# A change to a kernel

A Trainium2 kernel in raw Bass. Each change is traced through the code before it is run; then its result is given, and at the end why.

## The inputs

From the reference program:

~~~python
D_MODEL = 1024
BATCH = 1
SEQ = 1024
DEPTH = 1
DEC_BATCH = 8
DEC_SEQ = 1
PAST_LEN = 2048
PAGE_SIZE = 128
MIX_W = D_MODEL
ATTN_W = MIX_W // 2
POOL_W = MIX_W - ATTN_W
HEAD_DIM = 64
N_HEADS = ATTN_W // (2 * HEAD_DIM)
V_DIM = 2 * HEAD_DIM
IN_COLS = 3 * ATTN_W + POOL_W
POOL_WINDOWS = (2, 4, 8, 16)
N_POOL_GROUPS = len(POOL_WINDOWS)
POOL_GW = POOL_W // N_POOL_GROUPS
POOL_BUF = max(POOL_WINDOWS) - 1
ROPE_THETA = 10000.0
Q_BLOCK = 128
N_EXPERTS = 64
TOP_K = 8
N_EXPERT_GROUPS = 8
TOPK_GROUPS = 4
EXPERT_DIM = 256
SHARED_DIM = 256
ROUTED_SCALE = 2.5
MOE_BLOCK = 128
EPS = 1e-6
kernel_name = "hybrid_diffattn_pool_moe_step"
~~~

The reference program's inputs, by name, type and shape:

~~~text
x_prompt: float32 [1, 1024, 1024]
x_sample: float32 [8, 1, 1024]
c_prompt: float32 [1, 1024]
c_sample: float32 [8, 1024]
cache_k: float32 [1, 160, 128, 4, 128]
cache_v: float32 [1, 160, 128, 4, 128]
state_pool: float32 [1, 8, 15, 512]
page_table: int32 [8, 16]
ada_w: float32 [1, 1024, 6144]
ada_b: float32 [1, 6144]
pre_mix_g: float32 [1, 1024]
post_mix_g: float32 [1, 1024]
pre_ffn_g: float32 [1, 1024]
post_ffn_g: float32 [1, 1024]
w_in: float32 [1, 1024, 2048]
w_out: float32 [1, 1024, 1024]
lambda_q1: float32 [1, 64]
lambda_k1: float32 [1, 64]
lambda_q2: float32 [1, 64]
lambda_k2: float32 [1, 64]
subln_g: float32 [1, 128]
pool_w: float32 [1, 4, 128, 128]
pool_scale: float32 [1, 512]
router_w: float32 [1, 1024, 64]
router_bias: float32 [1, 64]
expert_w_gate: float32 [1, 64, 1024, 256]
expert_w_up: float32 [1, 64, 1024, 256]
expert_w_down: float32 [1, 64, 256, 1024]
shared_w_gate: float32 [1, 1024, 256]
shared_w_up: float32 [1, 1024, 256]
shared_w_down: float32 [1, 256, 1024]
~~~

## The kernel

This version passes the check below. Parts that the changes do not touch are left out, as marked.

~~~python
import math
from contextlib import ExitStack, contextmanager
import numpy as np
import concourse.bass as bass
from concourse import mybir
F32 = mybir.dt.float32
F32R = mybir.dt.float32r
I32 = mybir.dt.int32
U32 = mybir.dt.uint32
ALU = mybir.AluOpType
ACT = mybir.ActivationFunctionType
AX_X = mybir.AxisListType.X
RED = bass.bass_isa.ReduceOp
P = 128
# ... lines 15 to 31 left out
TOPK = 8
# ... lines 33 to 40 left out
PAIRS = NE // 2
MAIN = 3 * PAIRS
OVER = NTOK * TOPK // P
NBLK = MAIN + OVER
# ... lines 45 to 48 left out
NWIN = 3
MODS = 6
CAPS = [224] * 4 + [208] * 8 + [192] * 8 + [176] * 8 + [160] * 4 + [P] * PAIRS
def constants():
# ... lines 53 to 92 left out
    put("iota_p", np.tile(np.arange(NBLK), (P, 1)))
# ... lines 94 to 133 left out
def build(nc, ins, outs):
# ... lines 135 to 140 left out
    with ctx:
        ctx.enter_context(nc.allow_non_contiguous_dma(reason="small tables"))
        base = nc.sbuf_base + (-nc.sbuf_base) % 64
        def place(name, kb, shape, dt=F32):
            return nc.alloc_sbuf_tensor_at(name, shape, dt, offset=base + int(kb * 1024))
# ... lines 146 to 157 left out
        ps = ctx.enter_context(nc.psum_tensor("ps", [P, 8, 512], F32))
# ... lines 159 to 177 left out
        def c(name, rows=P):
# ... lines 179 to 265 left out
        with nc.Block() as block:
            @block.sync
            def _(sp):
# ... lines 269 to 285 left out
                def load_keys(first, end):
                    for p in range(first, min(end, NS * NPG)):
# ... lines 288 to 293 left out
                        keys, = addressed(sp, ck[bass.ds(page, 1)].rearrange("o p d -> p (o d)"))
# ... lines 295 to 374 left out
            def _(act):
# ... lines 376 to 384 left out
                def hT_copy(n, rows):
# ... lines 386 to 388 left out
                    act.activation((hT if n else hTs)[:, :, :], ps[:, 0:2, :].rearrange("p b (k t) -> p (b k) t", t=P)[:, :, 0:rows],
                                   ACT.Copy).then_inc(hT_here, 1)
                def z_v(n):
# ... lines 392 to 396 left out
                    act.activation(zb[n % 2][:, :], ps[:, 4, :], ACT.Copy).then_inc(z_here, 1)
                    act.wait_ge(v_proj, n)
                    act.activation(v_all[:, n - 1, :], ps[:, 5, :], ACT.Copy).then_inc(v_here, 1)
                def dT_copy(n, rows):
                    act.wait_ge(pool_mm, n + 1)
                    wait(act, y_mm, n)
                    act.activation(dT[:, :, 0:rows], ps[:, 6, :].rearrange("p (g t) -> p g t", t=P)[:, :, 0:rows],
                                   ACT.Copy).then_inc(dT_here, 1)
                def ada_copy(n, bank):
# ... lines 406 to 411 left out
                    act.activation(ae[:, n % 2, :], ps[0:AROWS, bank, 0:P], ACT.Copy).then_inc(ada_here, 1)
                def qkT_copy(n):
                    act.wait_ge(qk_tr, n)
                    wait(act, qT_out, 16 * (n - 1))
                    act.activation(qTs[:, :, :], ps[:, 0, :].rearrange("p (h t) -> p h t", t=P), ACT.Copy, scale=HD ** -0.5)
                    act.activation(kT[:, :, (n - 1) * P:n * P], ps[:, 1, :].rearrange("p (h t) -> p h t", t=P),
                                   ACT.Copy).then_inc(qkT_here, 1)
# ... lines 419 to 436 left out
                act.activation(cT[:, :, 0:NS + 1], ps[:, 0, 0:KC * (NS + 1)].rearrange("p (k n) -> p k n", k=KC),
                               ACT.Copy).then_inc(cT_here, 1)
# ... lines 439 to 443 left out
                for m in (A1, B1):
                    act.activation(mods[:, m, :], ps[:, 2 * m:2 * m + 2, :].rearrange("p b n -> p (b n)"), ACT.Copy
# ... lines 446 to 450 left out
                act.activation(samp[:, :, :], ps[0:32 * 3 + NS, 7, :].rearrange("p (a c) -> p a c", c=P), ACT.Copy
# ... lines 452 to 825 left out
        with nc.Block() as block:
            @block.sync
            def _(sp):
# ... lines 829 to 852 left out
                def load_values(p):
                    page = sp.value_load(tbl[0:1, p:p + 1], min_val=0, max_val=cache_v.shape[1] - 1)
                    vals, = addressed(sp, cv[bass.ds(page, 1)].rearrange("o p d -> p (o d)"))
# ... lines 856 to 950 left out
            def _(act):
# ... lines 952 to 960 left out
                def turned(s):
# ... lines 962 to 965 left out
                    act.activation(wtsT[s % 2][:, 0:i + 1, :], ps[:, 4:6, :].rearrange("p b (k t) -> p (b k) t", t=P)[:, 0:i + 1],
                                   ACT.Copy).then_inc(wt_here, 1)
# ... lines 968 to 973 left out
                def root_o(i):
                    act.wait_ge(o_sq, NH * i + NH)
                    act.activation(so[:, NH:2 * NH], so[:, 0:NH], ACT.Sqrt, bias=c("eps"), scale=1.0 / P).then_inc(o_root, 1)
                def root_m(i):
                    act.wait_ge(m_bias, i + 1)
                    act.activation(s3[:, 3:4], s3[:, 0:1], ACT.Sqrt, bias=s3[:, 2:3], scale=1.0 / D).then_inc(m_root, 1)
                def root_x(i):
                    act.wait_ge(x_bias, i + 1)
                    act.activation(s3[:, 7:8], s3[:, 4:5], ACT.Sqrt, bias=s3[:, 6:7], scale=1.0 / D).then_inc(x_root, 1)
                def round_pooled(i):
# ... lines 984 to 986 left out
                    act.activation(mix_hi[:, NH:, :], mixp[:, :, :], ACT.Copy).then_inc(hi_pool, 1)
                def round_attended(i):
                    act.wait_ge(oT_tr, i + 1)
                    act.activation(mix_hi[:, 0:NH, :], ps[:, 4, :].rearrange("p (h t) -> p h t", t=P), ACT.Copy,
                                   scale=subln[:, 0:1]).then_inc(hi_att, 1)
                def evict_m(i, half):
# ... lines 993 to 996 left out
                    act.activation(m_sb[:, cols], ps[:, 7, :], ACT.Copy).then_inc(m_here, 1)
# ... lines 998 to 1011 left out
                def evict_h2T(i, half, bank):
# ... lines 1013 to 1016 left out
                    act.activation(h2T[:, 4 * half:4 * half + 4, :], ps[:, bank, :].rearrange("p (k t) -> p k t", t=P), ACT.Copy
                                   ).then_inc(h2T_here, 1)
                def logits(i):
                    act.wait_ge(r_mm, i + 1)
                    act.activation(lg[:, i + 1, :], ps[:, 7, 0:NE], ACT.Copy).then_inc(lg_here, 1)
                def decoded(seq):
# ... lines 1023 to 1025 left out
                    act.activation(dec[:, :], ps[0:VROWS, 5 - 2 * (seq % 2), :], ACT.Copy).then_inc(dec_here, 1)
                    act.wait_ge(dec_here, seq + 1)
                    act.dma_start(dec_d[seq, 0:VROWS, :], dec[:, :]).then_inc(dec_out, 16)
                def evict_mS(half):
                    act.wait_ge(mS_mm, half + 1)
                    act.activation(mS[:, 512 * half:512 * half + 512], ps[0:NS, 7, :], ACT.Copy).then_inc(mS_here, 1)
                exponentials(0)
                for s in range(NI):
# ... lines 1034 to 1051 left out
                    if s < W_STEPS:
                        for c8 in (2 * s, 2 * s + 1):
                            act.wait_ge(w_here[c8 // 4], 16)
                            act.activation(w_hi[:, c8, :], w_raw[:, c8, :], ACT.Copy).then_inc(w_hi_made, 1)
                    for seq in closed_in(s):
                        decoded(seq)
                    if k == 0 and i >= 1:
# ... lines 1059 to 1063 left out
                        if i == 7:
                            act.wait_ge(samp_sq, 2)
                            act.activation(sS[0:NS, 3:4], sS[0:NS, 2:3], ACT.Sqrt, bias=c("eps", NS), scale=1.0 / D
                                           ).then_inc(samp_root, 1)
                    if s == 18:
                        act.wait_ge(samp_sq, 1)
                        act.activation(sS[:, 1:2], sS[:, 0:1], ACT.Sqrt, bias=c("eps", NS * NH), scale=1.0 / P).then_inc(samp_root, 1)
# ... lines 1071 to 1080 left out
                    if s == 20:
                        act.wait_ge(mpS_in, 16)
                        act.wait_ge(od_here, 1)
                        act.activation(msh[:, :, :], msr[:, :, :], ACT.Copy).then_inc(msh_made, 1)
# ... lines 1085 to 1089 left out
                act.activation(sS[0:NS, 5:6], sS[0:NS, 4:5], ACT.Sqrt, bias=c("eps", NS), scale=1.0 / D).then_inc(samp_root, 1)
# ... lines 1091 to 1106 left out
                act.activation(h2Ts[:, :, :], ps[:, 5, 0:KC * NS].rearrange("p (k t) -> p k t", t=NS), ACT.Copy).then_inc(h2S_here, 1)
# ... lines 1108 to 1110 left out
                act.activation(lg[0:NS, 0, :], ps[0:NS, 6, 0:NE], ACT.Copy).then_inc(lgS_here, 1)
# ... lines 1112 to 1475 left out
        T9 = NT + 1
# ... lines 1477 to 1487 left out
        top = place("top", 197.25, [P, T9, TOPK])
        dst_k = place("dst_k", 197.75, [P, T9, TOPK])
        wsum = place("wsum", 199.25, [P, 2, T9])
        dst_f = place("dst_f", 199.5, [P, T9 * TOPK])
        dst_i = place("dst_i", 199.8125, [P, T9 * TOPK], I32)
        rows_of = place("rows_of", 187, [P, 3, NE])
        ex = place("ex", 200.75, [NE, 16])
        key_r = place("key_r", 201, [NE, NE])
        cmp_e = place("cmp_e", 201.25, [NE, NE])
        cols_of = place("cols_of", 188, [NE, 3, NE])
        perm = place("perm", 189, [NE, NE])
        over_c = place("over_c", 189.25, [NE, NE])
        sums = place("sums", 154, [P, T9, NE])
        sums_made = sem("sums_made")
        tots = place("tots", 136, [P, T9, NE])
        blk_t = place("blk_t", 202, [P, T9 * TOPK], I32)
# ... lines 1504 to 1511 stand in the diff
        gu5_sb = [place(f"gu5_sb{j}", 190 + 2 * j, [P, 2 * F]) for j in range(2)]
        h5 = [place(f"h5_{j}", 203 + j, [P, F]) for j in range(2)]
        hT5 = [place(f"hT5_{j}", 139 + j, [P, FC, P]) for j in range(2)]
        zeros = place("zeros", 141, [P, D])
        tokb = place("tokb", 205, [P, NBLK], I32)
        raw_gu = [place(f"raw_gu{j}", 41 + 24 * ((j + 1) % RAWS), [P, 2, KC * F]) for j in range(RAWS)]
        raw_dn = [place(f"raw_dn{j}", 57 + 24 * ((j + 1) % RAWS), [P, FC, D]) for j in range(RAWS)]
        gu_in = [sem(f"gu_in{j}", keep=True) for j in range(RAWS)]
        dn_in = [sem(f"dn_in{j}", keep=True) for j in range(RAWS)]
        def rank_of(n):
            return n // 2 if n % 2 == 0 else NE - 1 - n // 2
        def load_gate_up(sp, n):
            e = sp.value_load(tbl[0:1, rank_of(n):rank_of(n) + 1], min_val=0, max_val=NE - 1)
            for h, w in enumerate((ew_gate, ew_up)):
                w_from, = addressed(sp, w[0][bass.ds(e, 1)].rearrange("o (p k) f -> p (o k f)", k=KC))
                sp.dma_start(raw_gu[n % RAWS][:, h, :], w_from).then_inc(gu_in[n % RAWS], 16)
            return e
        def load_down(sp, n, e):
            w_from, = addressed(sp, ew_down[0][bass.ds(e, 1)].rearrange("o (c p) n -> p (o c) n", p=P))
# ... lines 1531 to 1534 left out
        oh_p_made, oh_b_made, oh_b_ids, tok_mm = sem("oh_p_made"), sem("oh_b_made"), sem("oh_b_ids"), sem("tok_mm")
        wd_made, wsum_made, wd_scaled, wd_out = sem("wd_made"), sem("wsum_made"), sem("wd_scaled"), sem("wd_out")
        hx_in = [sem(f"hx_in{j}") for j in range(2)]
        y5_out = [sem(f"y5_out{j}") for j in range(2)]
        gu5, gu5_here, sg5_here, g5_made, h5_made, h5_tr, hT5_here, dn5, y5_here = (
            sem("gu5"), sem("gu5_here"), sem("sg5_here"), sem("g5_made"), sem("h5_made"), sem("h5_tr"), sem("hT5_here"), sem("dn5"), sem("y5_here"))
# ... lines 1541 to 1544 left out
        def route_sp(sp):
# ... lines 1546 to 1554 left out
            for t in range(T9):
                at_row, rows = rows_at(t)
                sp.dma_start(acc_d[1][at_row:at_row + rows, :], zeros[0:rows, :]).then_inc(zeros_out, 16)
                if t >= NWIN:
                    sp.dma_start(acc_d[0][at_row:at_row + rows, :], zeros[0:rows, :]).then_inc(zeros_out, 16)
            for t in range(2, NWIN):
# ... lines 1561 to 1569 left out
            sp.wait_ge(zeros_out, 16 * (2 * T9 - NWIN))
        def route_pool(pool):
# ... lines 1572 to 1590 left out
            for t in range(2, NWIN):
                products(t)
        def route_act(act):
            def gated(t):
# ... lines 1595 to 1598 left out
                act.activation(gu5_sb[t % 2][0:rows, :], ps[0:rows, 4 + t % 2, :], ACT.Copy).then_inc(gu5_here, 1)
                act.wait_ge(gu5_here, t + 1)
                act.activation(sg5[t % 2][0:rows, :], gu5_sb[t % 2][0:rows, 0:F], ACT.Sigmoid).then_inc(sg5_here, 1)
            def turned(t):
                _, rows = rows_at(t)
                act.wait_ge(h5_tr, t + 1)
                if t >= 2:
                    act.wait_ge(dn5, t - 1)
                act.activation(hT5[t % 2][:, :, 0:rows], ps[:, 4 + t % 2, 0:F].rearrange("p (c t) -> p c t", c=FC)[:, :, 0:rows],
                               ACT.Copy).then_inc(hT5_here, 1)
            def evict(t):
                at_row, rows = rows_at(t)
                act.wait_ge(dn5, t + 1)
                if t >= 2:
                    act.wait_ge(y5_out[t % 2], 16 * (t // 2))
                act.activation(y5[t % 2][0:rows, :], ps[0:rows, 6:8, :].rearrange("p b n -> p (b n)"), ACT.Copy
                               ).then_inc(y5_here, 1)
                act.wait_ge(y5_here, t + 1)
# ... lines 1617 to 1636 stand in the diff
                _, rows = rows_at(t)
                pe.wait_ge(hx_in[t % 2], 16 * (t // 2) + 16)
                if t >= 2:
                    pe.wait_ge(hT5_here, t - 1)
                for k in range(KC):
                    last = pe.matmul(ps[0:rows, 4 + t % 2, :].rearrange("p (a f) -> p a f", a=2), hx[t % 2][:, k, 0:rows],
                                     s_gu[:, :, k * F:(k + 1) * F], start=(k == 0), stop=(k == KC - 1))
                last.then_inc(gu5, 1)
            def turn_down(t):
                _, rows = rows_at(t)
                pe.wait_ge(h5_made, t + 1)
                for ch in range(FC):
                    last = pe.transpose(ps[:, 4 + t % 2, ch * P:ch * P + rows], h5[t % 2][0:rows, :].rearrange(
                        "t (p c) -> t c p", c=FC)[:, ch, :], c("ident", rows)[:, 0:rows])
                last.then_inc(h5_tr, 1)
                pe.wait_ge(hT5_here, t + 1)
                if t:
                    pe.wait_ge(y5_here, t)
                for half in range(2):
                    for ch in range(FC):
# ... lines 1657 to 1662 stand in the diff
            pe.wait_ge(mask_made, 1)
            first = ps[:, 0, :].rearrange("p (t e) -> p t e", e=NE)
            pe.matmul(first, c("before"), mask[:, 0:NT, :], start=True, stop=True)
            pe.matmul(ps[:, 1, 0:NE], c("before"), mask[:, NT, :], start=True, stop=False)
            pe.wait_ge(sums_made, 1)
            pe.matmul(first[:, 1:, :], c("ones"), sums[:, 0:NT - 1, :], start=False, stop=True, skip_group_check=True)
            pe.matmul(ps[:, 1, 0:NE], c("ones"), sums[:, NT - 1, :], start=False, stop=True)
            pe.matmul(ps[0:NE, 2, NE:NE + P], sums[:, NT, :], c("ones"), start=True, stop=True)
            pe.matmul(ps[:, 2, 0:NE], c("ones"), sums[:, NT, :], start=True, stop=True).then_inc(rank_mm, 1)
            pe.wait_ge(perm_made, 1)
            pe.matmul(ps[0:1, 3, 0:NE], c("block_id", NE), perm[:, :], start=True, stop=True).then_inc(order_mm, 1)
            pe.wait_ge(cols_made, 1)
            pe.matmul(ps[:, 2, 192:192 + 3 * NE], c("ones", NE), cols_of.rearrange("p a e -> p (a e)"), start=True, stop=True)
            pe.matmul(ps[0:NE, 2, 384:385], c("before", NE)[:, 0:NE], ex[:, 6:7], start=True, stop=True)
# ... lines 1677 to 1694 stand in the diff
                own(ins)
                own.wait()
            dve.wait_ge(rb_in, 16)
            dve.wait_ge(sig_here, 1)
            do(dve.tensor_tensor(sel[:, :, :], sig[:, :, :], rbias[:, :].unsqueeze(1).to_broadcast([P, T9, NE]), ALU.add))
            selg = sel.rearrange("p t (g e) -> p (t g) e", g=EG)
            at_pair = 0
            for d in range(1, EG):
                own(dve.tensor_tensor(pairs[:, :, at_pair:at_pair + EG - d], selg[:, :, 0:EG - d], selg[:, :, d:EG], ALU.add))
                at_pair += EG - d
            own.wait()
            do(dve.tensor_reduce(gsc[:, :], pairs[:, :, :], AX_X, ALU.max))
            gv = gsc[:, :].rearrange("p (t g) -> p t g", g=EG)
# ... lines 1708 to 1754 left out
            own(dve.tensor_scalar(light, rank, PAIRS - 0.5, None, ALU.is_gt))
            do(dve.tensor_scalar(first, rank, -6.0, float(2 * MAIN - 1), ALU.mult, ALU.add))
# ... lines 1757 to 1761 left out
            own(dve.tensor_scalar(shift, first, -float(P), float(MAIN * P), ALU.mult, ALU.add))
# ... lines 1763 to 1766 left out
            own(dve.tensor_scalar(cols_of[:, 2, :], c("before", NE)[:, 0:NE], over, float(P), ALU.mult, ALU.mult))
# ... lines 1768 to 1792 left out
            for t in range(T9):
                if t >= OH:
                    dve.wait_ge(tok_mm, t - OH + 1)
                dve.tensor_tensor(oh_b[t % OH][:, :, :], c("iota_p").unsqueeze(1).to_broadcast([P, TOPK, NBLK]),
                                  dst_b[:, t * TOPK:(t + 1) * TOPK].unsqueeze(2).to_broadcast([P, TOPK, NBLK]),
                                  ALU.is_equal).then_inc(oh_b_made, 1)
                dve.tensor_tensor(oh_p[t % OH][:, :, :], c("iota_p")[:, 0:P].unsqueeze(1).to_broadcast([P, TOPK, P]),
                                  dst_p[:, t * TOPK:(t + 1) * TOPK].unsqueeze(2).to_broadcast([P, TOPK, P]),
                                  ALU.is_equal).then_inc(oh_p_made, 1)
            dve.wait_ge(tok_mm, T9)
            dve.tensor_scalar(tokb[:, :], ps[:, 0, 0:NBLK], float(NTOK), None, ALU.add).then_inc(tok_ready, 1)
# ... lines 1804 to 1810 left out
        yb = [place(f"yb{j}", 17 + 4 * j, [P, D]) for j in range(2)]
        hi_gu = [place(f"hi_gu{j}", 137 + 24 * j, [P, 2, KC * F], F32R) for j in range(2)]
        hi_dn = [place(f"hi_dn{j}", 153 + 24 * j, [P, FC, D], F32R) for j in range(2)]
        lo_gu = [place(f"lo_gu{j}", 41 + 24 * ((j + 1) % RAWS), [P, 2, KC * F], F32R) for j in range(RAWS)]
        lo_dn = [place(f"lo_dn{j}", 57 + 24 * ((j + 1) % RAWS), [P, FC, D], F32R) for j in range(RAWS)]
        TOP = CAPS[0]
        xT_h = place("xT_h", 185, [P, KC * 2 * TOP], F32R)
        xT_l = [place("xT_lh", 33, [P, KC, P], F32R), place("xT_ll", 8.5, [P, KC, P], F32R)]
        hT_h = place("hT_h", 199, [P, FC, 2, TOP], F32R)
        hT_l = place("hT_l", 202.5, [P, FC, 2, P], F32R)
        half2 = place("half2", 2, [P, 2, TOP])
        gu_h = place("gu_h", 3.75, [P, 2, TOP])
        sg_h = place("sg_h", 5.5, [P, TOP])
        sg_l = place("sg_l", 6.375, [P, F])
# ... lines 1825 to 1831 stand in the diff
        sw2_in = sem("sw2_in")
        SH = range(NWIN, T9)
        hx2 = [place(f"hx2_{j}", 65 + 4 * j, [P, KC, P]) for j in range(T9 - NWIN)]
        hx2_in = [sem(f"hx2_in{j}") for j in range(T9 - NWIN)]
        wr_in = [sem(f"wr_in{j}") for j in range(4)]
        wslot_here = sem("wslot_here")
        xg_in = [sem(f"xg_in{j}") for j in range(2)]
        rows_out = [sem(f"rows_out{j}") for j in range(2)]
        x_tr, xT_hi_made, xT_made, gu_mm, sg_here, hb_made, h_tr, hT_hi_made, hT_made, dn_mm, y_here = (
            sem("x_tr"), sem("xT_hi_made"), sem("xT_made"), sem("gu_mm"), sem("sg_here"), sem("hb_made"), sem("h_tr"),
            sem("hT_hi_made"), sem("hT_made"), sem("dn_mm"), sem("y_here"))
        half2_here, sums_h, sgh_here, gated_h = sem("half2_here"), sem("sums_h"), sem("sgh_here"), sem("gated_h")
        hi_made, lo_made, xg_zero, dve4 = sem("hi_made"), sem("lo_made"), sem("xg_zero"), sem("dve4")
# ... lines 1845 to 1852 left out
        def turn_of(n, ch=1):
            return 3 * (n // 2) + (3 if n % 2 else 1 + ch)
        GU_CUTS, CUTS = 4, 6
        HEAVY_FIRST, HEAVY_MID, HEAVY_LATE, LIGHT_FIRST, LIGHT_LATE = range(5)
        def cuts_at(p, stage):
            heavy, light, after = 2 * p, 2 * p + 1, 2 * p + 2
            of = {HEAVY_FIRST: [(light, 0), (light, 1), (light, 2)],
                  HEAVY_MID: [(light, 3), (heavy, 4)],
                  HEAVY_LATE: [(heavy, 5), (light, 4)],
                  LIGHT_FIRST: [(light, 5), (after, 0), (after, 1)],
                  LIGHT_LATE: [(after, 2), (after, 3)]}[stage]
            return [(n, u) for n, u in of if n < NE]
# ... lines 1865 to 1867 left out
        for p in range(PAIRS):
            for stage in range(5):
                for cut in cuts_at(p, stage):
# ... lines 1871 to 1895 left out
        def experts_sp(sp):
            sp.wait_ge(dn5, NWIN)
# ... lines 1898 to 1908 left out
            for t in SH:
                sp.dma_start(hx2[t - NWIN][:, :, :], h2T_d[t].rearrange("p (k t) -> p k t", k=KC)).then_inc(hx2_in[t - NWIN], 16)
# ... lines 1911 to 1914 left out
        def experts_pool(pool):
            def gather(b):
                rows = rows_of_block(b)
                if b >= 2:
                    pool.wait_ge(x_tr, b - 1)
                pool.indirect_dma_start(out=xg[b % 2][0:rows, :], out_offset=None, in_=h2_d[:, :],
                                        in_offset=bass.IndirectOffsetOnAxis(ap=tokb[0:rows, b:b + 1], axis=0),
                                        bounds_check=NTOK - 1, oob_is_err=False).then_inc(xg_in[b % 2], 16)
                if b >= 4:
                    pool.wait_ge(wslot_here, b - 3)
                pool.indirect_dma_start(out=wr[b % 4][0:rows, :], out_offset=None, in_=wd_d[:, :],
                                        in_offset=bass.IndirectOffsetOnAxis(ap=tokb[0:rows, b:b + 1], axis=0),
                                        bounds_check=NTOK - 1, oob_is_err=False).then_inc(wr_in[b % 4], 16)
            def slot_weight(b):
# ... lines 1929 to 1937 stand in the diff
                pool.indirect_dma_start(out=acc_d[b % 2][:, :],
                                        out_offset=bass.IndirectOffsetOnAxis(ap=tokb[0:rows, b:b + 1], axis=0),
                                        in_=yb[b % 2][0:rows, :], in_offset=None, bounds_check=NTOK - 1, oob_is_err=False,
                                        compute_op=ALU.add).then_inc(rows_out[b % 2], 16)
            for j in range(2):
                pool.memset(xg[j][:, :], 0.0).then_inc(xg_zero, 1)
            for j in range(4):
                pool.memset(wr[j][:, :], 0.0).then_inc(xg_zero, 1)
# ... lines 1946 to 1964 stand in the diff
            def round_weights(cuts):
                for n, u in cuts:
                    if u < GU_CUTS:
                        act.wait_ge(gu_in[n % RAWS], 32 * (n // RAWS) + 32)
                        if n >= 2:
                            act.wait_ge(gu_mm, turn_of(n - 2))
                    else:
                        act.wait_ge(dn_in[n % RAWS], 16 * (n // RAWS) + 16)
                        if n >= 2:
                            act.wait_ge(dn_mm, last_block(n - 2) + 1)
                    act.activation(hi_cut(n, u), raw_cut(n, u), ACT.Copy).then_inc(hi_made, 1)
            def round_x(b):
                n = expert_of(b)
                act.wait_ge(x_tr, b + 1)
                if n >= 2:
                    act.wait_ge(gu_mm, turn_of(n - 2))
                act.activation(xT_part(b, 0), turned_x(b), ACT.Copy).then_inc(xT_hi_made, 1)
            def second_halves(p, ch):
                t, cap = 2 * p + ch, cap_of(2 * p)
# ... lines 1984 to 1989 stand in the diff
                act.wait_ge(sums_h, t + 1)
                if t:
                    act.wait_ge(gated_h, t)
                act.activation(sg_h[:, 0:cap], gu_h[:, gate_bank(p) - 2, 0:cap], ACT.Sigmoid).then_inc(sgh_here, 1)
            def round_h_heavy(p, ch):
                t, cap = 2 * p + ch, cap_of(2 * p)
                act.wait_ge(gated_h, t + 1)
                if p:
                    act.wait_ge(dn_mm, last_block(2 * p - 2) + 1)
                act.activation(hT_h[:, ch, 0, 0:cap], gu_h[:, gate_bank(p) - 2, 0:cap], ACT.Copy).then_inc(hT_hi_made, 1)
            def gate_light(p):
                act.wait_ge(gu_mm, turn_of(2 * p + 1))
                if p:
                    act.wait_ge(hb_made, p)
                act.activation(sg_l[:, :], ps[:, gate_bank(p), 0:F], ACT.Sigmoid).then_inc(sg_here, 1)
            def round_h_light(p):
                act.wait_ge(h_tr, p + 1)
                if p:
                    act.wait_ge(dn_mm, last_block(2 * p - 1) + 1)
                act.activation(hT_l[:, :, 0, :], ps[:, gate_bank(p), 0:F].rearrange("p (c t) -> p c t", c=FC), ACT.Copy
                               ).then_inc(hT_hi_made, 1)
            def evict(b):
                rows = rows_of_block(b)
                act.wait_ge(dn_mm, b + 1)
                act.wait_ge(wslot_here, b + 1)
# ... lines 2015 to 2027 stand in the diff
                if p:
                    evict(3 * p - 1)
                round_h_heavy(p, 0)
                round_weights(cuts_at(p, HEAVY_LATE))
                second_halves(p, 1)
                gate_heavy(p, 1)
                if p + 1 < PAIRS:
                    round_x(3 * p + 3)
                round_h_heavy(p, 1)
                round_weights(cuts_at(p, LIGHT_FIRST))
                gate_light(p)
                if p + 1 < PAIRS:
                    round_x(3 * p + 4)
                round_weights(cuts_at(p, LIGHT_LATE))
# ... lines 2042 to 2044 left out
            evict(MAIN - 1)
        def experts_pe(pe):
            def turn_x(b):
                pe.wait_ge(xg_in[b % 2], 16 * (b // 2) + 16)
                if b:
                    pe.wait_ge(xT_made, b)
                for k in range(KC):
                    last = pe.transpose(ps[:, k // 4, (k % 4) * P:(k % 4 + 1) * P],
                                        xg[b % 2].rearrange("t (p k) -> t k p", k=KC)[:, k, :], ident)
                last.then_inc(x_tr, 1)
            def gate_up_heavy(p, ch):
                n, cap = 2 * p, cap_of(2 * p)
                x = xT_heavy(n)
                pe.wait_ge(xT_made, 3 * p + 2)
# ... lines 2059 to 2064 stand in the diff
                        if h == 0 and ch == 0 and k % 2 == 0:
                            pe.wait_ge(lo_made, nth_cut[n, k // 2])
                        cols = slice(k * F + ch * P, k * F + (ch + 1) * P)
                        wh, wl = hi_gu[n % 2][:, h, cols], lo_gu[n % RAWS][:, h, cols]
                        if k < KC - 1:
                            pe.matmul(ps[:, bank, 0:2 * cap], wh, x[:, k, :, :].rearrange("p a t -> p (a t)"),
                                      start=(k == 0), stop=False)
                            pe.matmul(ps[:, bank, 0:cap], wl, x[:, k, 0, :], start=False, stop=False)
                        else:
                            pe.matmul(ps[:, bank, 0:cap], wl, x[:, k, 0, :], start=False, stop=False)
                            last = pe.matmul(ps[:, bank, 0:2 * cap], wh, x[:, k, :, :].rearrange("p a t -> p (a t)"),
                                             start=False, stop=True)
                last.then_inc(gu_mm, 1)
            def gate_up_light(p):
# ... lines 2079 to 2090 left out
            def down(b):
# ... lines 2092 to 2097 left out
                if b >= 2:
                    pe.wait_ge(y_here, b - 1)
                wh, wl = hi_dn[n % 2], lo_dn[n % RAWS]
                for half in range(2):
                    cols = slice(512 * half, 512 * half + 512)
                    for ch in range(FC):
                        for a, w in ((0, wh), (0, wl), (1, wh)):
                            last = pe.matmul(ps[0:rows, 4 + 2 * (b % 2) + half, :], hT[:, ch, a, tok], w[:, ch, cols],
                                             start=(ch == 0 and a == 0 and w is wh), stop=(ch == FC - 1 and a == 1))
                last.then_inc(dn_mm, 1)
            def turn_h(p):
                pe.wait_ge(hb_made, p + 1)
                for ch in range(FC):
                    last = pe.transpose(ps[:, gate_bank(p), ch * P:(ch + 1) * P], hb_l[:, ch * P:(ch + 1) * P], ident)
                last.then_inc(h_tr, 1)
# ... lines 2113 to 2119 stand in the diff
                gate_up_heavy(p, 1)
                if p + 1 < PAIRS:
                    turn_x(3 * p + 3)
                gate_up_light(p)
                if p + 1 < PAIRS:
                    turn_x(3 * p + 4)
                down(3 * p)
                down(3 * p + 1)
                turn_h(p)
            down(MAIN - 1)
        def experts_dve(dve):
            own = Own(dve, dve4)
            def rest_of_weights(cuts):
                for n, u in cuts:
# ... lines 2134 to 2139 stand in the diff
                cap = cap_of(2 * p)
                dve.wait_ge(half2_here, 2 * p + ch + 1)
                if ch:
                    dve.wait_ge(hT_made, turn_of(2 * p, 0))
                elif p:
                    dve.wait_ge(hT_made, turn_of(2 * p - 2, 1))
                dve.tensor_tensor(gu_h[:, :, 0:cap], ps[:, 2:4, 0:cap], half2[:, :, 0:cap], ALU.add).then_inc(sums_h, 1)
            def gated(p, ch):
                t, cap = 2 * p + ch, cap_of(2 * p)
                gate, up = gu_h[:, gate_bank(p) - 2, 0:cap], gu_h[:, 3 - gate_bank(p), 0:cap]
                dve.wait_ge(sgh_here, t + 1)
                own(dve.tensor_tensor(gate, gate, sg_h[:, 0:cap], ALU.mult))
                own.wait()
                dve.tensor_tensor(gate, gate, up, ALU.mult).then_inc(gated_h, 1)
# ... lines 2154 to 2158 left out
            def gated_light(p):
                bank = ps[:, gate_bank(p), :]
                dve.wait_ge(sg_here, p + 1)
                own(dve.tensor_tensor(sg_l[:, :], sg_l[:, :], bank[:, 0:F], ALU.mult))
                own.wait()
                if p:
                    dve.wait_ge(h_tr, p)
                dve.tensor_tensor(hb_l[:, :], sg_l[:, :], bank[:, F:2 * F], ALU.mult).then_inc(hb_made, 1)
            def rest_of_h_light(p):
                dve.wait_ge(hT_hi_made, turn_of(2 * p + 1))
                dve.tensor_tensor(hT_l[:, :, 1, :], ps[:, gate_bank(p), 0:F].rearrange("p (c t) -> p c t", c=FC),
                                  hT_l[:, :, 0, :].bitcast(F32), ALU.subtract).then_inc(hT_made, 1)
            rest_of_x(0)
# ... lines 2172 to 2179 stand in the diff
                rest_of_h_heavy(p, 0)
                rest_of_weights(cuts_at(p, HEAVY_LATE))
                add_halves(p, 1)
                gated(p, 1)
                if p + 1 < PAIRS:
                    rest_of_x(3 * p + 3)
                rest_of_h_heavy(p, 1)
                rest_of_weights(cuts_at(p, LIGHT_FIRST))
                gated_light(p)
                if p + 1 < PAIRS:
                    rest_of_x(3 * p + 4)
                rest_of_weights(cuts_at(p, LIGHT_LATE))
                rest_of_h_light(p)
# ... lines 2193 to 2210 left out
        def blocks_over(eng):
            def used(o):
                return eng.value_load(used_over[0:1, bass.ds(o, 1)], min_val=0, max_val=1)
# ... lines 2214 to 2219 left out
        def overflow_sp(sp):
            sp.sem_inc(o_dn_mm, 1)
            sp.wait_ge(dn_mm, MAIN)
            with blocks_over(sp) as o:
                e = sp.value_load(tbl[0:1, bass.ds(o + NE, 1)], min_val=0, max_val=NE - 1)
                gate, up, down = addressed(sp, *(w[0][bass.ds(e, 1)].rearrange("o (p k) f -> p (o k f)", k=KC)
                                                 for w in (ew_gate, ew_up)),
                                           ew_down[0][bass.ds(e, 1)].rearrange("o (p c) n -> p (o c n)", c=FC))
# ... lines 2228 to 2231 left out
        def overflow_pool(pool):
            pool.sem_inc(o_x_tr, 1)
            pool.wait_ge(dn_mm, MAIN)
            with blocks_over(pool) as o:
                pool.wait_ge(o_x_tr, o + 1)
                pool.tensor_copy(o_idx[:, :], tokb[:, bass.ds(o + MAIN, 1)]).then_inc(o_pool, 1)
                pool.wait_ge(o_pool, o + 1)
                pool.sem_inc(o_idx_here, 1)
                pool.indirect_dma_start(out=xo[:, :], out_offset=None, in_=h2_d[:, :],
                                        in_offset=bass.IndirectOffsetOnAxis(ap=o_idx[:, 0:1], axis=0),
                                        bounds_check=NTOK - 1, oob_is_err=False).then_inc(o_x_in, 16)
                pool.indirect_dma_start(out=wro[:, :], out_offset=None, in_=wd_d[:, :],
                                        in_offset=bass.IndirectOffsetOnAxis(ap=o_idx[:, 0:1], axis=0),
                                        bounds_check=NTOK - 1, oob_is_err=False).then_inc(o_wr_in, 16)
                e = pool.value_load(tbl[0:1, bass.ds(o + NE, 1)], min_val=0, max_val=NE - 1)
                pool.wait_ge(o_wr_in, 16 * o + 16)
                pool.tensor_copy(wso[:, :], wro[:, bass.ds(e, 1)]).then_inc(o_ws_here, 1)
                pool.wait_ge(o_y_here, o + 2)
                pool.sem_inc(o_add, 1)
                pool.indirect_dma_start(out=acc_d[0][:, :], out_offset=bass.IndirectOffsetOnAxis(ap=o_idx[:, 0:1], axis=0),
# ... lines 2252 to 2255 left out
        def overflow_act(act):
            act.sem_inc(o_free, 1)
            with blocks_over(act) as o:
                act.wait_ge(o_gu_mm, o + 1)
                act.wait_ge(hb_made, PAIRS)
# ... lines 2261 to 2264 left out
                act.activation(yo[:, :], ps[:, 4:6, :].rearrange("p b n -> p (b n)"), ACT.Copy, scale=wso[:, 0:1]
# ... lines 2266 to 2269 left out
        def overflow_pe(pe):
            pe.sem_inc(o_y_here, 1)
            with blocks_over(pe) as o:
                pe.wait_ge(y_here, MAIN)
# ... lines 2274 to 2325 left out
        def finish_sp(sp):
# ... lines 2327 to 2345 left out
            for j in range(2):
                sp.wait_ge(rows_out[j], 16 * (MAIN // 2))
# ... lines 2348 to 2359 left out
        def finish_act(act):
            def gated(t):
                u = t - NWIN
# ... lines 2363 to 2366 left out
            def turned(t):
                u = t - NWIN
# ... lines 2369 to 2371 left out
                act.activation(hT6[u % 2].rearrange("p c t -> p (c t)"), ps[:, u % 2, 0:F], ACT.Copy).then_inc(hT6_here, 1)
            def norm(q):
# ... lines 2374 to 2382 left out
                act.activation(s6[q % 2][0:rows, 1:2], s6[q % 2][0:rows, 0:1], ACT.Sqrt, bias=c("eps", rows), scale=1.0 / D
# ... lines 2384 to 2391 left out
            gated(NWIN)
# ... lines 2393 to 2398 left out
        def finish_pe(pe):
            def gate_up(t):
                u = t - NWIN
# ... lines 2402 to 2408 left out
            def turn_down(t):
                u = t - NWIN
                pe.wait_ge(h6_made, u + 1)
                for ch in range(FC):
                    last = pe.transpose(ps[:, u % 2, ch * P:(ch + 1) * P],
                                        h6[u % 2].rearrange("t (p c) -> t c p", c=FC)[:, ch, :], ident)
                last.then_inc(h6_tr, 1)
                pe.wait_ge(hT6_here, u + 1)
                if u == 0:
                    pe.wait_ge(y_here, MAIN)
                if u >= 2:
                    pe.wait_ge(summed, SEQ_T.index(t - 2) + 1)
                for half in range(2):
                    for ch in range(FC):
                        last = pe.matmul(ps[:, 4 + 2 * (u % 2) + half, :], hT6[u % 2][:, ch, :],
                                         s_dn2[:, ch, 512 * half:512 * half + 512], start=(ch == 0), stop=(ch == FC - 1))
                last.then_inc(dn6, 1)
            pe.wait_ge(sw2_in, 48)
            gate_up(NWIN)
            for t in SH:
                if t + 1 < T9:
                    gate_up(t + 1)
                turn_down(t)
        def finish_dve(dve):
            own = Own(dve, dve6)
            def hidden(t):
                u = t - NWIN
# ... lines 2436 to 2442 left out
            def total(q):
# ... lines 2444 to 2448 left out
                if t in SH:
                    u = t - NWIN
# ... lines 2451 to 2472 left out
            hidden(NWIN)
# ... lines 2474 to 2532 left out
~~~

## The check

Each version is built for the chip and then run in the instruction-level simulator with its race detector on. The run must end, and the outputs must be finite and agree with the reference within bounds. A version can fail by a data race, a semaphore race, a deadlock, NaN or inf, wrong values, a read of memory that it has not written, or a refusal by the build. The simulator fills memory that was never written with NaN and refuses most reads of bytes that still belong to an earlier tile.

## Change 1, to the kernel above

~~~diff
--- before.py
+++ after.py
@@ -1504,8 +1504,8 @@
         dst_b = place("dst_b", 202.3125, [P, T9 * TOPK])
         dst_p = place("dst_p", 202.625, [P, T9 * TOPK])
         OH = 3
-        oh_p = [place(f"oh_p{j}", 160 + 4 * j, [P, TOPK, P]) for j in range(OH)]
-        oh_b = [place(f"oh_b{j}", 172 + 5 * j, [P, TOPK, NBLK]) for j in range(OH)]
+        oh_p = [place(f"oh_p{j}", 160 + 4 * j, [P, TOPK, P], F32R) for j in range(OH)]
+        oh_b = [place(f"oh_b{j}", 172 + 5 * j, [P, TOPK, NBLK], F32R) for j in range(OH)]
         y5 = [place(f"y5_{j}", dead + 4 * j, [P, D]) for j in range(2)]
         hx = [place(f"hx{j}", 145 + 4 * j, [P, KC, P]) for j in range(2)]
         sg5 = [place(f"sg5_{j}", 194 + j, [P, F]) for j in range(2)]
@@ -1617,20 +1617,27 @@
                 act.dma_start(acc_d[0][at_row:at_row + rows, :], y5[t % 2][0:rows, :]).then_inc(y5_out[t % 2], 16)
             def numbered(t):
                 act.wait_ge(oh_b_made, t + 1)
-                act.activation(oh_b[t % OH][:, :, :], oh_b[t % OH][:, :, :], ACT.Copy,
+                act.activation(oh_b[t % OH][:, :, :], oh_b[t % OH][:, :, :].bitcast(F32), ACT.Copy,
                                scale=c("ids")[:, t:t + 1]).then_inc(oh_b_ids, 1)
             act.activation(sig[:, :, :], lg[:, :, :], ACT.Sigmoid).then_inc(sig_here, 1)
             gated(0)
             gated(1)
             turned(0)
             evict(0)
+            numbered(0)
+            numbered(1)
             gated(2)
+            numbered(2)
             turned(1)
+            numbered(3)
+            numbered(4)
             evict(1)
-            for t in range(T9):
-                numbered(t)
+            numbered(5)
             turned(2)
+            numbered(6)
+            numbered(7)
             evict(2)
+            numbered(8)
             act.wait_ge(zeros_out, 16 * (2 * T9 - NWIN))
         def route_pe(pe):
             def gate_up(t):
@@ -1657,6 +1664,13 @@
                         last = pe.matmul(ps[0:rows, 6 + half, :], hT5[t % 2][:, ch, 0:rows],
                                          s_dn[:, ch, 512 * half:512 * half + 512], start=(ch == 0), stop=(ch == FC - 1))
                 last.then_inc(dn5, 1)
+            def slots_of(t):
+                pe.wait_ge(oh_p_made, t + 1)
+                pe.wait_ge(oh_b_ids, t + 1)
+                for k in range(TOPK):
+                    last = pe.matmul(ps[:, 0, 0:NBLK], oh_p[t % OH][:, k, :], oh_b[t % OH][:, k, 0:NBLK],
+                                     start=(t == 0 and k == 0), stop=(t == T9 - 1 and k == TOPK - 1))
+                last.then_inc(tok_mm, 1)
             pe.wait_ge(sw_in, 48)
             gate_up(0)
             gate_up(1)
@@ -1677,18 +1691,18 @@
             pe.matmul(ps[0:1, 2, 385:386], ex[:, 6:7], c("ones", NE)[:, 0:1], start=True, stop=True).then_inc(rows_mm, 1)
             turn_down(0)
             gate_up(2)
+            slots_of(0)
+            slots_of(1)
+            slots_of(2)
             turn_down(1)
-            for t in range(T9):
-                pe.wait_ge(oh_p_made, t + 1)
-                pe.wait_ge(oh_b_ids, t + 1)
-                for k in range(TOPK):
-                    last = pe.matmul(ps[:, 0, 0:NBLK], oh_p[t % OH][:, k, :], oh_b[t % OH][:, k, 0:NBLK],
-                                     start=(t == 0 and k == 0), stop=(t == T9 - 1 and k == TOPK - 1))
-                last.then_inc(tok_mm, 1)
+            slots_of(3)
+            slots_of(4)
+            turn_down(2)
+            for t in range(5, T9):
+                slots_of(t)
             pe.wait_ge(over_made, 1)
             pe.matmul(ps[0:1, 3, NE:NE + OVER], c("ones", NE)[:, 0:1], over_c[:, 0:OVER], start=True, stop=True
                       ).then_inc(over_mm, 1)
-            turn_down(2)
         def route_dve(dve):
             own = Own(dve, dve3)
             def do(ins):
@@ -1825,7 +1839,7 @@
         hb_l = place("hb_l", 7.375, [P, F])
         assert at["cos"][0] * 4 <= 2 * 1024 and 12.5 * 1024 <= at["iota_e"][0] * 4
         wr = [place(f"wr{j}", 206 + 0.25 * j, [P, NE]) for j in range(4)]
-        wslot = [place(f"wslot{j}", 207 + j / 32, [P, 1]) for j in range(4)]
+        wslot = [place(f"wslot{j}", 207 + j / 32, [P, 1]) for j in range(6)]
         s_gu2 = place("s_gu2", 89, [P, 2, KC * F])
         s_dn2 = place("s_dn2", 105, [P, FC, D])
         x1_5 = [place(f"x1_5{j}", 113 + 4 * j if j < 6 else 41 + 4 * (j - 6), [P, D]) for j in range(T9)]
@@ -1929,9 +1943,9 @@
                 r = rank_of(expert_of(b))
                 e = pool.value_load(tbl[0:1, r:r + 1], min_val=0, max_val=NE - 1)
                 pool.wait_ge(wr_in[b % 4], 16 * (b // 4) + 16)
-                if b >= 4:
-                    pool.wait_ge(y_here, b - 3)
-                pool.tensor_copy(wslot[b % 4][:, :], wr[b % 4][:, bass.ds(e, 1)]).then_inc(wslot_here, 1)
+                if b >= 6:
+                    pool.wait_ge(y_here, b - 5)
+                pool.tensor_copy(wslot[b % 6][:, :], wr[b % 4][:, bass.ds(e, 1)]).then_inc(wslot_here, 1)
             def scatter(b):
                 rows = rows_of_block(b)
                 pool.wait_ge(y_here, b + 1)
@@ -1946,19 +1960,30 @@
             pool.wait_ge(xg_zero, 6)
             pool.wait_ge(wd_out, 32)
             pool.wait_ge(tok_ready, 1)
-            gather(0)
-            gather(1)
+            for b in range(4):
+                gather(b)
             pool.wait_ge(zeros_out, 16 * (2 * T9 - NWIN))
             for j in range(2):
                 pool.wait_ge(y5_out[j], 16 * ((NWIN + 1 - j) // 2))
-            for b in range(MAIN):
-                if b + 2 < MAIN:
-                    gather(b + 2)
-                slot_weight(b)
-                if b >= 3:
-                    scatter(b - 3)
-            for b in range(MAIN - 3, MAIN):
-                scatter(b)
+            slot_weight(0)
+            slot_weight(1)
+            for p in range(PAIRS):
+                if p:
+                    scatter(3 * p - 2)
+                if p + 1 < PAIRS:
+                    gather(3 * p + 4)
+                slot_weight(3 * p + 2)
+                if p:
+                    scatter(3 * p - 1)
+                if p + 1 < PAIRS:
+                    gather(3 * p + 5)
+                    slot_weight(3 * p + 3)
+                    if p + 2 < PAIRS:
+                        gather(3 * p + 6)
+                    slot_weight(3 * p + 4)
+                scatter(3 * p)
+            scatter(MAIN - 2)
+            scatter(MAIN - 1)
             for j in range(2):
                 pool.wait_ge(rows_out[j], 16 * (MAIN // 2))
         def experts_act(act):
@@ -1984,6 +2009,9 @@
                 act.wait_ge(gu_mm, turn_of(2 * p, ch))
                 if t:
                     act.wait_ge(sums_h, t)
+                else:
+                    for j in range(2):
+                        act.wait_ge(y5_out[j], 16 * ((NWIN + 1 - j) // 2))
                 act.activation(half2[:, :, 0:cap], ps[:, 2:4, cap:2 * cap], ACT.Copy).then_inc(half2_here, 1)
             def gate_heavy(p, ch):
                 t, cap = 2 * p + ch, cap_of(2 * p)
@@ -2015,13 +2043,13 @@
                 if b >= 2:
                     act.wait_ge(rows_out[b % 2], 16 * (b // 2))
                 act.activation(yb[b % 2][0:rows, :], ps[0:rows, 4 + 2 * (b % 2):6 + 2 * (b % 2), :].rearrange("p b n -> p (b n)"),
-                               ACT.Copy, scale=wslot[b % 4][0:rows, 0:1]).then_inc(y_here, 1)
+                               ACT.Copy, scale=wslot[b % 6][0:rows, 0:1]).then_inc(y_here, 1)
             round_x(0)
             round_weights([(0, u) for u in range(GU_CUTS)])
             round_x(1)
             for p in range(PAIRS):
+                round_weights(cuts_at(p, HEAVY_FIRST))
                 round_x(3 * p + 2)
-                round_weights(cuts_at(p, HEAVY_FIRST))
                 second_halves(p, 0)
                 gate_heavy(p, 0)
                 round_weights(cuts_at(p, HEAVY_MID))
@@ -2059,6 +2087,8 @@
                 if 2 * p + ch:
                     pe.wait_ge(sums_h, 2 * p + ch)
                 for h, bank in enumerate((gate_bank(p), 5 - gate_bank(p))):
+                    if h and ch == 0:
+                        turn_x(3 * p + 2)
                     if h and p and ch == 0:
                         pe.wait_ge(hT_made, turn_of(2 * p - 1))
                     for k in range(KC):
@@ -2113,7 +2143,6 @@
             turn_x(0)
             turn_x(1)
             for p in range(PAIRS):
-                turn_x(3 * p + 2)
                 gate_up_heavy(p, 0)
                 if p:
                     down(3 * p - 1)
@@ -2134,6 +2163,9 @@
                     dve.wait_ge(hi_made, nth_cut[n, u])
                     dve.tensor_tensor(lo_cut(n, u), raw_cut(n, u), hi_cut(n, u).bitcast(F32), ALU.subtract).then_inc(lo_made, 1)
             def rest_of_x(b):
+                if b == 2:
+                    for j in range(2):
+                        dve.wait_ge(y5_out[j], 16 * ((NWIN + 1 - j) // 2))
                 dve.wait_ge(xT_hi_made, b + 1)
                 dve.tensor_tensor(xT_part(b, 1), turned_x(b), xT_part(b, 0).bitcast(F32), ALU.subtract).then_inc(xT_made, 1)
             def add_halves(p, ch):
@@ -2172,8 +2204,8 @@
             rest_of_weights([(0, u) for u in range(GU_CUTS)])
             rest_of_x(1)
             for p in range(PAIRS):
+                rest_of_weights(cuts_at(p, HEAVY_FIRST))
                 rest_of_x(3 * p + 2)
-                rest_of_weights(cuts_at(p, HEAVY_FIRST))
                 add_halves(p, 0)
                 gated(p, 0)
                 rest_of_weights(cuts_at(p, HEAVY_MID))
~~~

### Trace

1. Hunks in order.
 - `oh_p`, `oh_b` become F32R; places 160 to 187 KiB are unchanged.
 - ACT route: `numbered(t)` reads `oh_b` through `.bitcast(F32)` and is interleaved with `gated/turned/evict`.
 - PE route: new `slots_of(t)` (bank 0, `tok_mm`); slots 0-2, `turn_down(1)`, slots 3-4, `turn_down(2)`, slots 5-8, then the `over_c` matmul.
 - `wslot` grows from 4 to 6 columns at 207 + j/32 KiB; `slot_weight` and `evict` index by `b % 6`.
 - Pool: four gathers up front, then gathers, slot weights and scatters reordered.
 - ACT `second_halves` and DVE `rest_of_x(2)` gain `y5_out` waits.
 - ACT and DVE: HEAVY_FIRST cuts precede `round_x/rest_of_x(3p+2)`.
 - PE: `turn_x(3p+2)` moves between the two halves of `gate_up_heavy(p, 0)`.

2. Operand legality. MAIN = 96 and the 8 sample rows give NTOK = 1032, so OVER = 64 and NBLK = 160. One `oh_b` is 8*160*4 = 5120 bytes, matching its 5 KiB stride; F32R keeps 4 bytes. Both matmul operands are F32R together, and both are written as F32R: `oh_p` by the DVE compare, `oh_b` by the compare and then the ACT copy. DVE subtracts and ACT copies already write F32R tiles in this kernel. Output is 160 columns of fp32 in bank 0. Legal on the printed lines.

3. Does F32R lose token numbers? `oh_p` holds 0 or 1, exact. `oh_b` holds a one-hot times `c("ids")`, and `tokb` adds NTOK, which suggests integers of magnitude up to about 1032, needing 11 significant bits. The definition of `ids` is left out, and the Trainium skill does not give F32R's mantissa width. The hi/lo split for weights shows rounding but not a width below 11 bits. If each slot has a single token, the sum adds zeros to one value. A small open risk.

4. Route deadlock by hand.
 - PE `turn_down(0)` needs `turned(0)`, which ACT runs before any `numbered`. `evict(0)` follows dn5=1.
 - `numbered(0)`, `numbered(1)` need `oh_b_made` 1 and 2: DVE has OH = 3 free slots, and the rank matmuls precede `turn_down(0)`.
 - `gated(2)` needs gu5=3; PE issues `gate_up(2)` before `slots_of(0)`. `numbered(2)` then permits slots 0-2.
 - `turned(1)` needs h5_tr=2, from `turn_down(1)` after slot 2, already numbered.
 - `numbered(3)` and `numbered(4)` need DVE t=3,4, which need tok_mm 1 and 2: done.
 - `evict(1)` needs dn5=2. `numbered(5)` needs tok_mm 3: slot 2 is done.
 - PE runs slots 3-4, then `turn_down(2)` waits y5_here 2 (`evict(1)`) and hT5_here 3 (`turned(2)`, after `numbered(5)`). No cycle.
 - `numbered(6)`, `numbered(7)` need tok_mm 4 and 5: slots 3 and 4. `evict(2)` needs dn5=3. `numbered(8)` needs tok_mm 6: slot 5, which follows `turn_down(2)` and needs oh_b_ids 6. Closed.

5. Bank 0 accumulation. The group opens at t=0,k=0 and closes at t=8,k=7. The interleaved `turn_down` calls write banks 4/5 and 6/7, so no other `first_mm` touches bank 0; the Trainium skill's PSUM page confines its clearing to one bank. Bank 0's rank results are consumed before DVE makes `oh_b`, which `slots_of(0)` awaits. Closed.

6. Formerly dn5=3 came after every slot matmul; `experts_sp` starts with `sp.wait_ge(dn5, NWIN)`. Could its loads now hit live `oh_*`? The printed targets are raw weights, from 41 KiB up to below `hi_gu` at 137, and `hx2` at 65 to 89; `oh_*` begins at 160. `tots` at 136 is consumed before `oh_b`, and dn5=3 still implies slots 0-4. The first overwriters of 160-187 are `hi_gu`, `hi_dn` and `xT_h`. ACT reaches them after `round_x(0)`, which waits x_tr=1; that transpose needs `gather(0)`, which needs `tok_ready`, hence tok_mm 9. The SP lines 1898-1908 are left out.

7. `y5` and gathers 2-3. These now precede Pool's `y5_out` waits, so block 2's transpose no longer implies the y5 stores. The new waits are 16*((4-j)//2): 32 for j=0 (t=0,2), 16 for j=1 (t=1), exact. `half2` at 2 KiB is guarded on ACT; `gu_h` follows `half2_here`; `sg_h` and `sg_l` come later on ACT, `hb_l` after them; `xT_ll` at 8.5 is guarded in `rest_of_x(2)`. Does `xT_lh` at 33 need one? `dead` is left out; the guards fit a region inside 2 to 12.5 KiB. Nothing printed contradicts that.

8. Pool order, p=0: gathers 0-3 (gather(2) waits x_tr 1, gather(3) x_tr 2; PE's `turn_x(0)` and `turn_x(1)` need only gathers 0-1). Then weights 0,1; gather(4) with x_tr 3 and wslot 1; weight 2; gather(5) with x_tr 4 and wslot 2; weight 3; gather(6) with x_tr 5 and wslot 3; weight 4; scatter(0). `turn_x(4)` needs gather(4), already issued, and precedes `down(0)`. No cycle.
 Middle p: `turn_x(3p+2)` and `turn_x(3p+3)` use gathers of trip p-1; `turn_x(3p+4)` uses gather(3p+4), held only by scatter(3p-2), whose `down` belongs to trip p-1. `evict(3p-1)` needs scatter(3p-3), last of trip p-1; `evict(3p)` needs scatter(3p-2).
 Weight waits: 3p+2 wants y_here 3p-3, 3p+3 wants 3p-2, 3p+4 wants 3p-1; the preceding scatters have already awaited at least those.
 Last: p=29 issues 91, 92, 93; p=30 issues 94, 95; p=31 does weight 95 and scatters 91, 92, 93; then 94, 95. Each `rows_out` reaches 48*16. Closed.

9. Buffer reuse. `wslot[b % 6]` is overwritten after y_here b-5, meaning `evict(b-6)` is done. `wr[b % 4]` is regathered after wslot_here b-3, meaning the copy of b-4 is done. `xg` reuse keeps x_tr. Accumulating scatters into one `acc_d` are a hazard when they overlap, by the Trainium skill's DMA page; `scatter(b)` needs `evict(b)`, which waited `rows_out` for scatter(b-2). Ordered.

10. `wslot` space: the last column starts at 207*1024+160 and ends 4 bytes later. A tile at 207.125 KiB still in use would collide; no printed `place` is there, though several are left out.

11. PE nested `turn_x(3p+2)`: banks 0-1, while the heavy group uses 2-3. Its xT_made wait, 3p+2, equals the one at the top of `gate_up_heavy`. It occurs once per p (h=1, ch=0). ACT's HEAVY_FIRST cuts for the light expert wait gu_mm = turn_of(2p-1) = 3p, complete from trip p-1. DVE follows the same order, so `hi_made`, `lo_made` and `nth_cut` counts stay matched. PE then waits hT_made 3p, given by `rest_of_h_light(p-1)`, which precedes on DVE. `round_x(3p+2)` needs x_tr, independent of later ACT work. Closed.

12. Weighing: no failing order is visible. The riskiest new accesses are gathers 2-3 ahead of the y5 drain, closed by the added `y5_out` waits, and the slots after dn5=3, closed by x_tr through `tok_ready`. Left open are F32R's exactness for ids and hidden tiles near 207.125 KiB. The forecast is a pass.

Verdict before the run: it passes the check (chance of passing: 77 in 100).

### Result

The version passed the check.

## Why change 1 passed

A near version failed with a data race:

~~~text
RaceCondition: Single-core race (core 0)
WRITE(xT_ll_9911) without proper synchronization with prior op READ(y5_1_9872) that updates y5_out1 to 16, but this WRITE only waited on y5_out1 >= 0 since its last clear or decrement (48 increments before that are not counted). The prior op is SDMA packets on HWDGE queue of Activation (qActDynamicHW) engines 0,1,2,3,4,5,6,7,8,9,10,11,12,13,14,15 (#52 on engine 0).
[cut]
~~~

From that version to this one:

~~~diff
--- before.py
+++ after.py
@@ -2010,4 +2010,7 @@
                 if t:
                     act.wait_ge(sums_h, t)
+                else:
+                    for j in range(2):
+                        act.wait_ge(y5_out[j], 16 * ((NWIN + 1 - j) // 2))
                 act.activation(half2[:, :, 0:cap], ps[:, 2:4, cap:2 * cap], ACT.Copy).then_inc(half2_here, 1)
             def gate_heavy(p, ch):
@@ -2161,4 +2164,7 @@
                     dve.tensor_tensor(lo_cut(n, u), raw_cut(n, u), hi_cut(n, u).bitcast(F32), ALU.subtract).then_inc(lo_made, 1)
             def rest_of_x(b):
+                if b == 2:
+                    for j in range(2):
+                        dve.wait_ge(y5_out[j], 16 * ((NWIN + 1 - j) // 2))
                 dve.wait_ge(xT_hi_made, b + 1)
                 dve.tensor_tensor(xT_part(b, 1), turned_x(b), xT_part(b, 0).bitcast(F32), ALU.subtract).then_inc(xT_made, 1)
~~~

The riskiest move is `for b in range(4): gather(b)` ahead of Pool's `y5_out` waits. In the kernel before the change, `gather(2)` stood behind those waits. So block 2's `xg_in`, `turn_x(2)` and everything after them implied that the `y5` stores had drained. The early gathers drop that link.

`xT_ll`, 4 KiB at 8.5 KiB, shares bytes with `y5_1`, as the message shows. The version passes because `rest_of_x` has `if b == 2:` with `dve.wait_ge(y5_out[j], ...)`. The counts are 32 for j=0 (tiles 0 and 2) and 16 for j=1 (tile 1).

The near version differs only by lacking the two waits. Its message names `WRITE(xT_ll_9911)` against `READ(y5_1_9872)`, which raises `y5_out1` to 16, with the writer having waited only for `>= 0`. The writer is likely `rest_of_x(2)` on DVE, since `xT_part` is left out. The ACT wait in `second_halves` guards `half2` at 2 KiB in the same way; no run shows that pair racing.

The deciding rule comes from the message: a compute instruction's write over a DMA's source must be ordered after that DMA's completion, here by a wait on that DMA's semaphore, either the writer's own or one that it follows from. The Trainium skill agrees that the full semaphore count shows the data has landed.

The trace in hindsight. The forecast was right. Step 7 decided it: it saw that block 2's transpose no longer implies the stores, and recounted 32 and 16.

No step's conclusion is false. One phrase in step 8 is too strong: `gather(3p+4)` is not held only by scatter(3p-2), since `pool.wait_ge(x_tr, b - 1)` also makes it wait for `turn_x(3p+2)`. PE runs that transpose earlier in the same trip, so there is still no cycle.

The pass settles the doubts on F32R ids (step 3), hidden tiles near 207.125 KiB (step 10) and `xT_lh` at 33 (step 7), for the simulator only; chip not run. Steps resting on left-out lines include step 4, which leaves open who raises `h5_made`; step 5, on when bank 0's rank results are read; step 6, whose 41 to 137 KiB span needs RAWS = 4, not printed; and step 7, where `dead` is not printed.

To carry over. When a DMA-issuing or gather call moves ahead of a wait, list every later writer that relied on that wait through the gather's semaphore, and check that each has its own wait on the DMA that still reads the overlapped bytes, or follows a step that has one.
